# A change to a kernel

A Trainium2 kernel in Tile for eight cores. Each change is traced through the code before it is run; then its result is given, and at the end why.

## The inputs

From the reference program:

~~~python
D_MODEL = 1024
BATCH = 1
SEQ = 256
DEPTH = 2
HEAD_DIM = 64
A_HEADS = 4
A_WIDTH = A_HEADS * HEAD_DIM
B_WIDTH = 256
SHORT_CONV = 3
C_WIDTH = 256
CONF_CONV = 31
D_Q_HEADS = 8
D_KV_HEADS = 2
D_GROUP = D_Q_HEADS // D_KV_HEADS
D_WIDTH = D_Q_HEADS * HEAD_DIM
D_KV_WIDTH = D_KV_HEADS * HEAD_DIM
WINDOW = 128
Q_BLOCK = 128
N_BRANCH = 4
REL_BUCKETS = 32
REL_MAX_DIST = 128
PLE_DIM = 256
D_FF = 2816
EPS = 1e-6
NEG_INF = -1e30
A_QKV_END = 3 * A_WIDTH
A_F_END = A_QKV_END + A_HEADS
B_END = A_F_END + 3 * B_WIDTH
C_END = B_END + 2 * C_WIDTH
D_END = C_END + D_WIDTH + 2 * D_KV_WIDTH
N_IN = D_END + N_BRANCH * D_MODEL
kernel_name = 'hybrid_gated_parallel_mixer'
_drawn_inputs = setup_float32
def setup_float32(seed: int = 0) -> dict:
    key = jax.random.key(0)
    ks = iter(jax.random.split(key, 48))
    def nrm(shape, scale):
        return scale * jax.random.normal(next(ks), shape, jnp.float32)
    def gain(shape):
        return 1.0 + nrm(shape, 0.05)
    D, F = D_MODEL, D_FF
    return {
        'x': nrm((BATCH, SEQ, D), 1.0),
        'p': nrm((DEPTH, BATCH, SEQ, PLE_DIM), 1.0),
        'ffn1_norm_pre': gain((DEPTH, D)),
        'ffn1_w_gu': nrm((DEPTH, D, 2 * F), D ** -0.5),
        'ffn1_w_down': nrm((DEPTH, F, D), F ** -0.5),
        'ffn1_norm_post': gain((DEPTH, D)),
        'mix_norm_pre': gain((DEPTH, D)),
        'w_in': nrm((DEPTH, D, N_IN), D ** -0.5),
        'b_forget': 3.0 + nrm((DEPTH, A_HEADS), 1.0),
        'b_gate': nrm((DEPTH, N_BRANCH * D), 0.1),
        'conv_short': nrm((DEPTH, SHORT_CONV, B_WIDTH), SHORT_CONV ** -0.5),
        'conv_dw': nrm((DEPTH, CONF_CONV, C_WIDTH), CONF_CONV ** -0.5),
        'conv_dw_bias': nrm((DEPTH, C_WIDTH), 0.02),
        'conv_ln_gain': gain((DEPTH, C_WIDTH)),
        'conv_ln_bias': nrm((DEPTH, C_WIDTH), 0.02),
        'attn_sinks': nrm((DEPTH, D_Q_HEADS), 0.5),
        'rel_bias': nrm((REL_BUCKETS, D_Q_HEADS), 0.5),
        'w_br_a': nrm((DEPTH, A_WIDTH, D), A_WIDTH ** -0.5),
        'w_br_b': nrm((DEPTH, B_WIDTH, D), B_WIDTH ** -0.5),
        'w_br_c': nrm((DEPTH, C_WIDTH, D), C_WIDTH ** -0.5),
        'w_br_d': nrm((DEPTH, D_WIDTH, D), D_WIDTH ** -0.5),
        'w_o': nrm((DEPTH, D, D), D ** -0.5),
        'mix_norm_post': gain((DEPTH, D)),
        'ffn2_norm_pre': gain((DEPTH, D)),
        'ffn2_w_gu': nrm((DEPTH, D, 2 * F), D ** -0.5),
        'ffn2_w_down': nrm((DEPTH, F, D), F ** -0.5),
        'ffn2_norm_post': gain((DEPTH, D)),
        'ple_norm_gate': gain((DEPTH, D)),
        'w_ple_gate': nrm((DEPTH, D, D), D ** -0.5),
        'w_ple': nrm((DEPTH, PLE_DIM, D), PLE_DIM ** -0.5),
        'ple_norm_post': gain((DEPTH, D)),
    }
def setup_float32(seed=0):
    import zlib
    import numpy as np
    out = dict(_drawn_inputs(seed))
    spreads = {}
    factors = {'conv_dw_bias': 2.863, 'conv_ln_bias': 6.015, 'attn_sinks': 8.0, 'ple_norm_gate': 6.13}
    for name, (base, spread) in spreads.items():
        noise = np.random.default_rng([zlib.crc32(name.encode()), seed]).standard_normal(out[name].shape)
        drawn = base * np.exp(spread * noise) if base else spread * noise
        out[name] = __import__('jax').numpy.asarray(drawn.astype(out[name].dtype))
    for name, factor in factors.items():
        out[name] = (out[name] * factor).astype(out[name].dtype)
    return out
def setup_inputs():
    return {k: jnp.asarray(v).astype(jnp.bfloat16) for k, v in setup_float32(0).items()}
~~~

## The kernel

This version passes the check below. Parts that the changes do not touch are left out, as marked.

~~~python
import math
import numpy as np
import ml_dtypes
import concourse.bass as bass
from concourse import mybir
BF = mybir.dt.bfloat16
F32 = mybir.dt.float32
I32 = mybir.dt.int32
ALU = mybir.AluOpType
AF = mybir.ActivationFunctionType
AX = mybir.AxisListType
ALL = ("core_a", "core_b", "hbm")
D = 1024
FL = 352
A_F = 768
B0 = 772
C0 = B0 + 768
D0 = C0 + 512
G0 = D0 + 768
# ... lines 20 to 27 stand in the diff
        "ffn2_w_down": (None, ALL, None),
        "w_o": (None, ALL, None),
        "w_br_a": (None, None, ALL),
# ... lines 31 to 39 left out
def _consts():
    ident = np.eye(128, dtype=np.float32)
    j = np.arange(128)[:, None]
    kk = np.arange(256)[None, :]
# ... lines 44 to 65 left out
    return np.concatenate([ident, tri, mask, dm, oh, cj, sel], axis=1).astype(ml_dtypes.bfloat16)
def kernel(tc, ins, outs):
    nc = tc.nc
    V, S, P, T, SP = nc.vector, nc.scalar, nc.gpsimd, nc.tensor, nc.sync
    GROUPS = [list(range(8))]
    out = outs[0]
    from contextlib import ExitStack
    ctx = ExitStack()
    cst = ctx.enter_context(tc.tile_pool(name="cst", bufs=1))
    wp = ctx.enter_context(tc.tile_pool(name="wp", bufs=1))
# ... lines 76 to 82 stand in the diff
    pid = SP.partition_id()
    S.preload_act_table_set("natural_log_exp_and_others")
    xs = cst.tile([32, 1024], BF, name="xs")
    for h in range(2):
        SP.dma_start(out=xs[16 * h:16 * h + 16, :], in_=ins["x"][0, bass.ds(pid * 16 + 128 * h, 16), :])
    tab = nc.inline_tensor(_consts(), name="ktab")
    cid = cst.tile([128, 128], BF, name="cid")
    S.dma_start(out=cid[:], in_=tab[:, 0:128])
    grow0 = cst.tile([16, 128], BF, name="grow0")
    S.dma_start(out=grow0[:], in_=ins["ffn1_norm_pre"].rearrange("l (c p) -> (l c) p", p=128))
    ident = cid[:]
    cn = cst.tile([128, 1184], BF, name="cn")
    P.dma_start(out=cn[:, 128:1184], in_=tab[:, 128:1184])
    tri, cmask = cn[:, 128:384], cn[:, 384:512]
    dmask = cn[:, 512:544]
# ... lines 98 to 103 stand in the diff
        for v in out.shape:
            n *= v
        cost = n * x / 330e3
        acc = 0.0
        if len(bulk) >= 6:
            for prev, c in reversed(bulk):
                acc += c
                if acc >= WINDOW:
                    tc.add_manual_dep(d.ins, prev.ins.name,
                                      mybir.DependencyInfo(mybir.DependencyClass.Sync, mybir.DependencyReason.DATA),
# ... lines 114 to 119 stand in the diff
        for o, c in ((0, 0), (352, 2816)):
# ... lines 121 to 132 stand in the diff
        def lw(dst, n, off):
            ld(t[:, :, dst:dst + n], src[:, :, bass.ds(off, n)], 2.2)
        lw(T3, 32, pid * 32 + C0)
        lw(T3 + 32, 32, pid * 32 + (C0 + 256))
        lw(T3 + 64, 32, pid * 32 + (B0 + 256))
        lw(T3 + 96, 32, pid * 32 + (B0 + 512))
        lw(QK1, 64, pid * 64 + D0)
# ... lines 140 to 154 stand in the diff
        ld(t[:, 4:6, :], ins["w_br_a"][L].rearrange("(q b) n -> q b n", b=2))
        ld(t[:, 6:8, :], ins["w_br_b"][L].rearrange("(q b) n -> q b n", b=2))
        ld(t[:, 8:10, :], ins["w_br_c"][L].rearrange("(q b) n -> q b n", b=2))
        wbr[L] = t
# ... lines 159 to 176 stand in the diff
        def __init__(self, banks):
            self.free = [0.0, 0.0, 0.0]
            self.tasks, self.ev, self.seq = [], {}, 0
            self.banks = [0.0] * banks
        def add(self, gen, t, prio, parent=None):
            task = dict(gen=gen, t=t, prio=prio, req=None, parent=parent, kids=0, seq=self.seq, val=None)
            self.seq += 1
            self.tasks.append(task)
            self.step(task)
        def step(self, task):
            while True:
                try:
                    req = task["gen"].send(task["val"])
                except StopIteration:
                    self.tasks.remove(task)
                    p = task["parent"]
                    if p is not None:
                        p["kids"] -= 1
                        p["t"] = max(p["t"], task["t"])
                        if p["kids"] == 0:
                            p["req"] = ("go",)
                    return
                task["val"] = None
# ... lines 200 to 205 stand in the diff
                    task["req"] = ("join",)
                    task["kids"] = len(req[1])
                    for g in req[1]:
                        pr = task["prio"]
                        if isinstance(g, tuple):
                            g, pr = g[0], pr + g[1]
                        self.add(g, task["t"], pr, task)
                    return
                elif k == "give":
                    self.banks.append(task["t"])
                else:
                    task["req"] = req
                    return
        def start(self, task):
            r = task["req"]
            if r[0] == "join":
                return None
            if r[0] == "go":
                return task["t"]
            if r[0] == "wait":
# ... lines 226 to 232 stand in the diff
                for task in self.tasks:
                    s0 = self.start(task)
                    if s0 is None:
                        continue
                    key = (s0, task["prio"], task["t"], task["seq"])
                    if best is None or key < best[0]:
                        best = (key, task)
                assert best is not None, [(k["req"], k["seq"]) for k in self.tasks]
                (s0, _, _, _), task = best
                r = task["req"]
                task["t"] = s0
                if r[0] == "bank":
                    self.banks.remove(min(self.banks))
                    task["val"] = pb.tile([128, 512], F32, name="bank")
# ... lines 247 to 252 stand in the diff
    def act(n=128, ps=0):
        return (ACT_, 0.10 + n / 1200.0 + 0.02 * ps)
    def dve(n=128):
        return (DVE_, 0.07 + n / 960.0)
    BANK, GIVE = ("bank",), ("give",)
    EX = (2.6, 1.5)
    ones = cst.tile([128, 128], BF, name="ones")
    V.memset(ones[:], 1.0)
    onesD = cst.tile([128, 128], BF, name="onesD")
    V.memset(onesD[:], 1.0 / 256)
    nJ = cst.tile([128, 128], BF, name="nJ")
    V.memset(nJ[:], -1.0 / 256)
    epsb = cst.tile([128, 1], F32, name="epsb")
# ... lines 266 to 276 stand in the diff
        V.memset(t[:], 0.0)
        x4s.append(t)
        t = cst.tile([96, 264], BF, name=f"x3{L}")
        V.memset(t[:], 0.0)
        x3s.append(t)
        for h in range(2):
            t = cst.tile([128, 2, 128], BF, name=f"vp{L}{h}")
            V.memset(t[:], 0.0)
            vps[L, h] = t
    def gain(i, L):
        if i == 0:
            return g0[:, 8 * L:8 * L + 8].unsqueeze(2).broadcast_to([128, 8, 16])
        return gt[:, i, L, :].unsqueeze(2).broadcast_to([128, 8, 16])
    def bc(r, n=16):
        return r[:].unsqueeze(1).broadcast_to([128, 8, n])
    def ag(h, dst, src, pattern="R p f -> S p R f", sizes=None):
        with tc.collective(replica_groups=GROUPS, shared_outs=[dst], sems=1, stream=f"h{h}") as cc:
            (recv,) = cc.sems
            inc = cc.remote_dma_broadcast_einops(dst, src, remote_sem=recv, repeat=pattern, sizes=sizes)
            cc.wait_inc(recv, inc, acquire=[dst])
    def a2a(h, dst, src):
        with tc.collective(replica_groups=GROUPS, shared_outs=[dst], sems=1, stream=f"h{h}") as cc:
            (recv,) = cc.sems
            inc = cc.remote_dma_broadcast_einops(dst, src, remote_sem=recv, rearrange="R p S f -> S p R f")
            cc.wait_inc(recv, inc, acquire=[dst])
    hs = [None, None]
    def rstd(s, sq, o, n=16):
# ... lines 304 to 313 left out
    def pre_norm(h, gi, L, s, o, dst):
        hv = hs[h]
        sq = ap2.tile([128, 8, 16], BF, name=f"sq{h}")
        hg = ap2.tile([128, 8, 16], F32, name=f"hg{h}")
        yield act()
        S.activation(sq[:], hv[:], AF.Square)
        yield dve()
        V.tensor_tensor(hg[:], hv[:], gain(gi, L), ALU.mult)
        r = yield from rstd(s, sq, o)
        yield dve()
        first[h] = V.tensor_tensor(dst, hg[:], bc(r), ALU.mult)
    def gather_u(h, gi, L, s, o):
        u = ap2.tile([128, 8, 16], BF, name=f"u{h}")
        yield from pre_norm(h, gi, L, s, o, u[:])
        U = ap2.tile([128, 8, 8, 16], BF, name=f"U{h}", tag=f"U{h}")
        ag(h, U[:].rearrange("p r c t -> p r (c t)"), u[:].rearrange("p c t -> p (c t)"))
        yield ("set", ("U", h))
        yield ("lat", EX[L])
        return U
    def reduce_post(h, sA, gi, L, f):
        rv = ap2.tile([128, 8, 128], BF, name=f"rv{h}", tag=f"rv{h}")
        a2a(h, rv[:], sA[:].rearrange("p s c t -> p s (c t)"))
        yield ("lat", EX[L])
        yield mm(8)
        for r in range(8):
            T.matmul(f[:, 0:128], lhsT=ident, rhs=rv[:, r, :], start=(r == 0), stop=(r == 7))
        fv = f[:, 0:128].rearrange("p (c t) -> p c t", c=8)
        sq = ap2.tile([128, 8, 16], BF, name=f"sq{h}")
        yield act(128, 1)
        S.activation(sq[:], fv, AF.Square)
        fg = ap2.tile([128, 8, 16], F32, name=f"hg{h}")
        yield dve()
        V.tensor_tensor(fg[:], fv, gain(gi, L), ALU.mult)
        r = yield from rstd(f, sq, 128)
        t = ap2.tile([128, 8, 16], F32, name=f"pt{h}")
        yield dve()
        V.tensor_tensor(t[:], fg[:], bc(r), ALU.mult)
        hn = hp.tile([128, 8, 16], F32, name=f"h{h}")
        yield dve()
# ... lines 353 to 410 stand in the diff
            S.activation(e[0:n, :], e[0:n, :], AF.Ln, bias=1.0)
            yield act(w)
# ... lines 413 to 430 stand in the diff
    lng = cst.tile([128, 2, 2, 2], BF, name="lng")
    r4 = cst.tile([1, 4], BF, name="r4")
    rel = cst.tile([33, 1], BF, name="rel")
    V.memset(rel[32:33, :], 1.0)
    ps_ = cst.tile([32, 2, 256], BF, name="ps_")
    def small_loads_sp():
        for L in range(2):
            SP.dma_start(out=srow[4 * L:4 * L + 4, :],
                         in_=ins["b_gate"][L, :].rearrange("(b n) -> b n", b=4)[:, bass.ds(pid * 128, 128)])
        SP.dma_start(out=r4[:, 2:4], in_=ins["b_forget"].rearrange("l h -> h l")[bass.ds(pid // 2, 1), :])
        for L in range(2):
# ... lines 442 to 446 left out
    for L in range(2):
# ... lines 448 to 455 left out
    for L in range(2):
# ... lines 457 to 461 left out
    def small_loads(a, b, after=None):
# ... lines 463 to 468 left out
    st = cst.tile([128, 32], F32, name="st")
    cdw, csh, bm = [], [], []
    lnn = cst.tile([128, 2, 2, 2], F32, name="lnn")
    lnp = cst.tile([128, 2, 2, 2], F32, name="lnp")
    sc4 = cst.tile([128, 4], F32, name="sc4")
    pT = cst.tile([128, 2, 2, 32], BF, name="pT")
# ... lines 475 to 487 left out
    def prep_mix():
# ... lines 489 to 509 left out
        S.dma_start(out=scr[:].rearrange("(q i) -> q i", i=384), in_=tz[:])
        base = cst.tile([128, 256], BF, name="bmb")
        S.dma_start(out=base[:], in_=scr[127:127 + 128 * 383].rearrange("(q i) -> q i", i=383)[:, 0:256])
        for L in range(2):
# ... lines 514 to 528 left out
        for L in range(2):
# ... lines 530 to 534 left out
            bm.append(t)
        yield ("set", "prep")
    def prep_p():
        b = yield BANK
        yield mm(4, 32)
        for L in range(2):
            for k in range(2):
                o = 32 * (2 * L + k)
                T.matmul(b[:, o:o + 32], lhsT=ps_[:, L, 128 * k:128 * k + 128], rhs=cid[0:32, 0:32], start=True, stop=True)
# ... lines 544 to 550 stand in the diff
            for k in range(2):
                T.matmul(b[:, 32 * m:32 * m + 32], lhsT=wpl[L][:, k, 128 * m:128 * m + 128], rhs=pT[:, L, k, :],
                         start=(k == 0), stop=(k == 1))
        bv = b[:, 0:256].rearrange("p (c t) -> p c t", c=8)
        sq = ap2.tile([128, 8, 32], BF, name="sqp")
        yield act(256)
        S.activation(sq[:], bv, AF.Square)
        pg = ap2.tile([128, 8, 32], F32, name="pgp")
        yield dve(256)
        V.tensor_tensor(pg[:], bv, gt[:, 7, L, :].unsqueeze(2).broadcast_to([128, 8, 32]), ALU.mult)
        r = yield from rstd(b, sq, 256, 32)
        t = cst.tile([128, 8, 32], F32, name=f"pn{L}")
        yield dve(256)
        V.tensor_tensor(t[:], pg[:], bc(r, 32), ALU.mult)
        yield GIVE
# ... lines 566 to 571 stand in the diff
        K = (h, L)
        nk = 128 * (h + 1)
        tb = yield BANK
        qb = yield BANK
        vb = yield BANK
        uc = ap2.tile([128, 8, 128], BF, name=f"uc{h}", tag=f"rv{h}")
# ... lines 578 to 581 left out
        kTs[h], lhs_[h] = kT, lh
        gth = ap2.tile([128, 4, 128], BF, name=f"gth{h}")
# ... lines 584 to 606 stand in the diff
            yield dve(512)
# ... lines 608 to 626 stand in the diff
                S.activation(e[:, 256 * q:256 * q + 256], e[:, 256 * q:256 * q + 256], AF.Ln, bias=1.0)
            for q in range(2):
                yield act(256)
                S.activation(gth[:].rearrange("p g t -> p (g t)")[:, 256 * q:256 * q + 256],
                             e[:, 256 * q:256 * q + 256], AF.Exp, scale=-1.0)
        def br_c():
            yield ("wait", ("T3", K))
            yield ("wait", "prepc")
            if h == 1:
                yield ("wait", ("glu", (0, L)))
# ... lines 637 to 650 left out
            cb = yield BANK
# ... lines 652 to 661 left out
            for s in range(2):
                T.matmul(cb[:, 128 * s:128 * s + 128], lhsT=cJ,
                         rhs=Yc[:, s, :], start=True, stop=False)
                T.matmul(cb[:, 128 * s:128 * s + 128], lhsT=nJ[:], rhs=Yc[:, 1 - s, :], start=False, stop=True)
            sqc = ap2.tile([128, 2, 128], BF, name=f"sqc{h}")
            yield act(256, 1)
            S.activation(sqc[:].rearrange("p s t -> p (s t)"), cb[:, 0:256], AF.Square)
            yield mm(2)
            for s in range(2):
                T.matmul(cb[:, 256:384], lhsT=onesD[:], rhs=sqc[:, s, :], start=(s == 0), stop=(s == 1))
            rb = ap2.tile([128, 128], F32, name=f"rb{h}")
            yield act(128, 1)
# ... lines 674 to 698 stand in the diff
            if h == 1:
                yield ("wait", ("xb", (0, L)))
            cgs = ap2.tile([32, 128], F32, name=f"cgs{h}")
            yield act(128, 1)
            S.copy(cgs[:], tb[64:96, 0:128])
            c = 128 * h + 2
            yield dve()
            V.tensor_tensor(x3[0:32, c:c + 128], cgs[:], tb[96:128, 0:128], ALU.mult)
            for j in range(1, 3):
                yield dve(64)
# ... lines 709 to 717 stand in the diff
            T.matmul(yps[0:32, 128:256], lhsT=csh[L][:], rhs=x3[:, 128 * h:128 * h + 128], start=True, stop=True)
            ybt = ap2.tile([32, 128], BF, name=f"ybt{h}")
            yield dve()
            V.tensor_tensor(ybt[:], yps[0:32, 128:256], bgs[:], ALU.mult)
            yield mm(1)
            T.matmul(yps[:, 0:128], lhsT=selB, rhs=ybt[:], start=True, stop=False)
            yield ("set", ("B", K))
        def qk():
            yield ("wait", ("K", K))
            yield act(128, 1)
            S.activation(qT[:], qb[:, 0:128], AF.Copy, scale=0.125)
            yield act(128, 1)
            S.copy(kT[:], qb[:, 128:256])
# ... lines 731 to 740 stand in the diff
            e = sm.tile([128, 1], F32, name="lf_e")
            yield act(8)
            S.activation(e[:], zm[:], AF.Exp)
            y = sm.tile([128, 1], F32, name="lf_y")
            yield act(8)
            S.activation(y[:], e[:], AF.Ln, bias=1.0)
            nlf = sm.tile([128, 1], F32, name="lf_n")
            yield dve(8)
            V.scalar_tensor_tensor(nlf[:], nz[:], 0.0, y[:], ALU.max, ALU.add)
            yield dve()
            V.tensor_scalar(lh[:, 0, :], ones[:], nlf[:], None, ALU.mult)
            yield dve()
            V.scalar_tensor_tensor(lh[:, 1, :], ones[:], nlf[:], lh[:, 0, :], ALU.mult, ALU.subtract)
# ... lines 754 to 764 stand in the diff
            yield ("wait", "prep" if br == "d" else ("lh", K))
            s = yield BANK
            x = 0 if br == "d" else 1
            if br == "d":
                n = nk + 1
                yield mm(3 * (h + 1))
                T.matmul(s[:, 0:n], lhsT=ident, rhs=bm[L][:, 256 - nk:257], start=True, stop=False)
            else:
                n = nk
# ... lines 774 to 785 left out
            pr = ap2.tile([128, 257], BF, name=f"pr{br}{h}")
# ... lines 787 to 806 left out
            yield ("wait", ("vp", K))
            yield ("wait", ("B", K) if br == "d" else ("D", K))
# ... lines 809 to 822 left out
        def free_qv():
            yield ("wait", ("xb", K))
            yield ("wait", ("glu", K))
            yield GIVE
            for k in ("vp", "lh", "B"):
                yield ("wait", (k, K))
            yield GIVE
        m4 = ap2.tile([128, 4, 128], BF, name=f"m4{h}")
        m1 = ap2.tile([128, 128], BF, name=f"m1{h}")
        bbs = {}
# ... lines 833 to 853 stand in the diff
        yield ("fork", [(pe(), 0), (ucopy(), 0), (br_c(), -1), (qk(), 0), (vv(), 0), (vcopy(), 0), (br_b(), 0), (attn(), 0),
                        (gates2(), 5), (free_qv(), 0), (fin(), 0)])
        bb = bbs["c"]
        yield mm(2)
# ... lines 858 to 882 stand in the diff
        S.activation(tg[:], pe[:], AF.Exp, scale=-1.0)
        yield mm(2)
        for e in range(2):
            T.matmul(b[:, 256 + 128 * e:384 + 128 * e], lhsT=tg[:, 128 * e:128 * e + 128], rhs=ident, start=True, stop=True)
        t = ap2.tile([128, 8, 16], F32, name=f"pt{h}")
        tv = b[:, 256:512].rearrange("p (e j t) -> p e j t", e=2, j=4)
        yield ("wait", f"pn{L}")
        for e in range(2):
            yield dve(64)
            V.tensor_tensor(t[:].rearrange("p (j e) t -> p e j t", e=2)[:, e], tv[:, e, :, 0:16],
                            pn[L][:, :, 16 * h:16 * h + 16].rearrange("p (j e) t -> p e j t", e=2)[:, e], ALU.mult)
        yield GIVE
        hn = hp.tile([128, 8, 16], F32, name=f"h{h}")
        yield dve()
        V.tensor_tensor(hn[:], hs[h][:], t[:], ALU.add)
        hs[h] = hn
    ident = cid[:]
# ... lines 900 to 917 stand in the diff
        ob = [None, None]
        ob[0] = yield BANK
        ob[1] = yield BANK
        yield mm(8)
        for c in range(8):
            T.matmul(ob[c // 4][0:16, 128 * (c % 4):128 * (c % 4) + 128], lhsT=hb[:, c, :], rhs=ident, start=True, stop=True)
        ot = ap2.tile([16, 1024], BF, name=f"ot{h}", tag=f"sA{h}")
        yield act(512)
        S.copy(ot[:, 0:512], ob[0][0:16, :])
# ... lines 927 to 929 left out
        yield GIVE
        O = ap2.tile([128, 1024], BF, name=f"O{h}", tag=f"U{h}")
        ag(h, O[:], ot[:], "R t f -> S (R t) f")
        SP.dma_start(out=out[0, 128 * h:128 * h + 128, :], in_=O[:])
    def prep():
        yield ("wait", ("U", 1))
        small_loads(NPRE, len(small), first[1])
        yield ("lat", 7.0)
        yield from prep_gains()
# ... lines 939 to 947 stand in the diff
        load_gu(2, 0)
        load_dn(2, 0)
# ... lines 950 to 960 left out
    load_dn(1, 0)
    small_loads_sp()
# ... lines 963 to 970 stand in the diff
        T.matmul(xp[:, 32 * c:32 * c + 32], lhsT=xs[:, 128 * c:128 * c + 128], rhs=cid[0:32, 0:32], start=True, stop=True)
    for h in range(2):
        t = hp.tile([128, 8, 16], F32, name=f"h{h}")
        V.tensor_copy(t[:], xp[:, 0:256].rearrange("p (c x) -> p c x", c=8)[:, :, 16 * h:16 * h + 16])
        hs[h] = t
    small_loads(0, NPRE)
# ... lines 977 to 984 stand in the diff
    ctx.close()
~~~

## The check

Each version is built for the chip and then run in the instruction-level simulator with its race detector on. The run must end, and the outputs must be finite and agree with the reference within bounds. A version can fail by a data race, a semaphore race, a deadlock, NaN or inf, wrong values, a read of memory that it has not written, or a refusal by the build. The simulator fills memory that was never written with NaN and refuses most reads of bytes that still belong to an earlier tile. Tile gives a tile its slot at its first write; tiles of one tag take their slots in the order in which the code first writes them, while other ready work may be reordered; a deadlock over slots is found when the kernel is built.

## Change 1, to the kernel above

~~~diff
--- before.py
+++ after.py
@@ -20,8 +20,9 @@
 EPS = 1e-6
 NEG = -1e30
 WINDOW = 2.6
-QK1, QK2, T3, T4, GT, VF = 0, 128, 256, 384, 416, 928
-WIN_N = 928 + 97
+SHARE = 0.72
+QK1, QK2, T3, TV, GT, F1 = 0, 128, 256, 384, 512, 1024
+WIN_N = 1025
 def input_shard_spec():
     return {
         "ffn1_w_down": (None, ALL, None),
@@ -76,7 +77,8 @@
     ap2 = ctx.enter_context(tc.tile_pool(name="act", bufs=1))
     hp = ctx.enter_context(tc.tile_pool(name="hp", bufs=2))
     sm = ctx.enter_context(tc.tile_pool(name="sm", bufs=4))
-    pb = ctx.enter_context(tc.tile_pool(name="pb", bufs=8, space=bass.MemoryType.PSUM))
+    pb = ctx.enter_context(tc.tile_pool(name="pb", bufs=6, space=bass.MemoryType.PSUM))
+    pr_ = ctx.enter_context(tc.tile_pool(name="pr", bufs=1, space=bass.MemoryType.PSUM))
     dr = ctx.enter_context(tc.tile_pool(name="dr", bufs=1, space=bass.MemoryType.DRAM))
     blk = tc.block(name="net", schedule_with_timeline_sim=True)
     blk.__enter__()
@@ -98,6 +100,7 @@
     cJ, selB = cn[:, 928:1056], cn[0:32, 1056:1184]
     wgu, wdn, win, wbr, wo, wpg, wpl = {}, {}, {}, {}, {}, {}, {}
     bulk = []
+    clock, arrive = [3.2], {}
     def ld(out, in_, x=1.0):
         d = SP.dma_start(out=out, in_=in_)
         n = 2
@@ -114,6 +117,7 @@
                                       reason="pace the weight stream")
                     break
         bulk.append((d, cost))
+        clock[0] += cost / SHARE
     def load_gu(f, L):
         t = wp.tile([128, 8, 704], BF, name=f"wgu{f}{L}", tag="wgu", bufs=3)
         src = ins[f"ffn{f}_w_gu"][L].rearrange("(k p) n -> p k n", p=128)
@@ -121,12 +125,14 @@
             for q in range(2):
                 ld(t[:, 4 * q:4 * q + 4, o:o + 352], src[:, 4 * q:4 * q + 4, bass.ds(pid * FL + c, FL)])
         wgu[f, L] = t
+        arrive["gu", f, L] = clock[0]
     def load_dn(f, L):
         t = wp.tile([128, 3, 1024], BF, name=f"wdn{f}{L}", tag="wdn", bufs=3)
         src = ins[f"ffn{f}_w_down"][L]
         ld(t[:, 0:2, :], src[0:256, :].rearrange("(k p) n -> p k n", p=128))
         ld(t[0:96, 2, :], src[256:352, :])
         wdn[f, L] = t
+        arrive["dn", f, L] = clock[0]
     def load_win(L):
         t = wp.tile([128, 8, WIN_N], BF, name=f"win{L}", tag="win")
         src = ins["w_in"][L].rearrange("(k p) n -> p k n", p=128)
@@ -140,15 +146,16 @@
         lw(QK1 + 64, 64, (pid // 2) * 64)
         lw(QK2, 64, (pid // 4) * 64 + (D0 + 512))
         lw(QK2 + 64, 64, (pid // 2) * 64 + 256)
-        lw(VF, 64, (pid // 4) * 64 + (D0 + 640))
-        lw(VF + 64, 32, pid * 32 + 512)
-        lw(VF + 96, 1, (pid // 2) + A_F)
-        lw(T4, 32, pid * 32 + B0)
+        lw(F1, 1, (pid // 2) + A_F)
+        lw(TV + 32, 64, (pid // 4) * 64 + (D0 + 640))
+        lw(TV + 96, 32, pid * 32 + 512)
+        lw(TV, 32, pid * 32 + B0)
         for b in range(4):
             for q in range(2):
                 ld(t[:, 4 * q:4 * q + 4, GT + 128 * b:GT + 128 * b + 128],
                    src[:, 4 * q:4 * q + 4, bass.ds(pid * 128 + (G0 + 1024 * b), 128)], 2.0)
         win[L] = t
+        arrive["win", L] = clock[0]
     def load_mix(L):
         t = wp.tile([128, 10, 128], BF, name=f"wbr{L}")
         ld(t[:, 0:4, :], ins["w_br_d"][L].rearrange("(q b) n -> q b n", b=4))
@@ -159,18 +166,21 @@
         t = wp.tile([128, 1024], BF, name=f"wo{L}")
         ld(t[:], ins["w_o"][L])
         wo[L] = t
+        arrive["wo", L] = clock[0]
     def load_pg(L):
         t = wp.tile([128, 8, 1024], BF, name=f"wpg{L}")
         src = ins["w_ple_gate"][L].rearrange("(k p) n -> p k n", p=128)
         for q in range(8):
             ld(t[:, q:q + 1, :], src[:, q:q + 1, :])
         wpg[L] = t
+        arrive["pg", L] = clock[0]
     def load_pl(L):
         t = wp.tile([128, 2, 1024], BF, name=f"wpl{L}")
         src = ins["w_ple"][L].rearrange("(k p) n -> p k n", p=128)
         for q in range(2):
             ld(t[:, q:q + 1, :], src[:, q:q + 1, :])
         wpl[L] = t
+        arrive["pl", L] = clock[0]
     PE_, ACT_, DVE_ = 0, 1, 2
     HOP = 0.15
     class Order:
@@ -200,6 +210,8 @@
                 k = req[0]
                 if k == "set":
                     self.ev[req[1]] = task["t"]
+                elif k == "prio":
+                    task["prio"] += req[1]
                 elif k == "lat":
                     task["t"] += req[1]
                 elif k == "fork":
@@ -226,7 +238,10 @@
                 return max(task["t"], self.ev[r[1]]) if r[1] in self.ev else None
             if r[0] == "bank":
                 return max(task["t"], min(self.banks)) if self.banks else None
-            return max(task["t"], self.free[r[0]])
+            t = task["t"]
+            if r[0] == PE_ and task.get("pe") == t:
+                t -= HOP
+            return max(t, self.free[r[0]])
         def run(self):
             while self.tasks:
                 best = None
@@ -247,6 +262,7 @@
                 elif r[0] not in ("go", "wait"):
                     self.free[r[0]] = s0 + r[1]
                     task["t"] = s0 + r[1] + HOP
+                    task["pe"] = task["t"] if r[0] == PE_ else None
                 self.step(task)
     def mm(n, cols=128):
         return (PE_, n * (cols / 1950.0 + 0.002))
@@ -266,11 +282,14 @@
     V.memset(epsb[:], EPS)
     gt = cst.tile([128, 8, 2, 8], F32, name="gt")
     g0 = cst.tile([128, 16], F32, name="g0")
-    upad = []
+    upad, sqpad = [], []
     for h in range(2):
         t = cst.tile([128, 8, 32], BF, name=f"upad{h}")
         V.memset(t[:], 0.0)
         upad.append(t)
+        t = cst.tile([128, 8, 32], BF, name=f"sqpad{h}")
+        V.memset(t[:], 0.0)
+        sqpad.append(t)
     x4s, x3s, vps = [], [], {}
     for L in range(2):
         t = cst.tile([128, 288], BF, name=f"x4{L}")
@@ -353,58 +372,77 @@
         V.tensor_tensor(hn[:], hs[h][:], t[:], ALU.add)
         hs[h] = hn
     def norm_gather(h, sA, g1, g2, L):
-        f = yield BANK
-        yield from reduce_post(h, sA, g1, L, f)
-        U = yield from gather_u(h, g2, L, f, 160)
-        yield GIVE
+        yield ("prio", -3)
+        yield from reduce_post(h, sA, g1, L, fb[h])
+        U = yield from gather_u(h, g2, L, fb[h], 160)
+        yield ("prio", 3)
         return U
-    def out_proj(h, lhs, rhs, nk):
+    def out_proj(h, lhs, rhs, nk, last=None, res=None):
         sA = ap2.tile([128, 8, 8, 16], BF, name=f"sA{h}", tag=f"sA{h}")
+        if res is not None:
+            res.append(sA)
+        uid[0] += 1
+        u = uid[0]
+        bk = {}
+        def mmul(c0, m, ks):
+            for k in ks:
+                T.matmul(bk[c0][:, 128 * (m - c0):128 * (m - c0) + 128], lhsT=lhs(m, k), rhs=rhs(k),
+                         start=(k == 0), stop=(k == nk - 1))
+        def pe():
+            groups = ((0, 4), (4, 6), (6, 8))
+            early = set()
+            if last is not None:
+                for c0, c1 in groups:
+                    bk[c0] = yield BANK
+                    yield mm(nk - 1)
+                    mmul(c0, c0, range(nk - 1))
+                yield ("wait", last)
+            for c0, c1 in groups:
+                if last is None:
+                    bk[c0] = yield BANK
+                for m in range(c0, c1):
+                    ks = range(nk - 1, nk) if last is not None and m == c0 else range(nk)
+                    yield mm(len(ks))
+                    mmul(c0, m, ks)
+                yield ("set", (u, c0))
+        left = {0: 1, 4: 1, 6: 2}
+        def evac(b, c0, c1, eng):
+            yield ("wait", (u, b))
+            src = bk[b][:, 128 * (c0 - b):128 * (c1 - b)].rearrange("p (c s t) -> p s c t", c=c1 - c0, s=8)
+            yield act(128 * (c1 - c0)) if eng is S else dve(128 * (c1 - c0))
+            (S.copy if eng is S else V.tensor_copy)(sA[:, :, c0:c1, :], src)
+            left[b] -= 1
+            if left[b] == 0:
+                yield GIVE
+        yield ("fork", [pe(), evac(0, 0, 4, S), evac(4, 4, 6, V), evac(6, 6, 7, V), evac(6, 7, 8, S)])
+        return sA
+    uid = [0]
+    def ffn(h, U, f, L):
+        wg, wd = wgu[f, L], wdn[f, L]
+        hid = ap2.tile([128, 3, 128], BF, name=f"hid{h}")
         uid[0] += 1
         u = uid[0]
         bk = {}
         def pe():
-            for c0, c1 in ((0, 4), (4, 6), (6, 8)):
-                bk[c0] = yield BANK
-                yield mm(nk * (c1 - c0))
-                for m in range(c0, c1):
-                    for k in range(nk):
-                        T.matmul(bk[c0][:, 128 * (m - c0):128 * (m - c0) + 128], lhsT=lhs(m, k), rhs=rhs(k),
-                                 start=(k == 0), stop=(k == nk - 1))
-                yield ("set", (u, c0))
-        def evac(c0, c1, eng):
-            yield ("wait", (u, c0))
-            src = bk[c0][:, 0:128 * (c1 - c0)].rearrange("p (c s t) -> p s c t", c=c1 - c0, s=8)
-            yield act(128 * (c1 - c0)) if eng is S else dve(128 * (c1 - c0))
-            (S.copy if eng is S else V.tensor_copy)(sA[:, :, c0:c1, :], src)
-            yield GIVE
-        yield ("fork", [pe(), evac(0, 4, S), evac(4, 6, V), evac(6, 8, S)])
-        return sA
-    uid = [0]
-    def ffn(h, U, f, L):
-        wg, wd = wgu[f, L], wdn[f, L]
-        gb0 = yield BANK
-        gb1 = yield BANK
-        ub = yield BANK
-        hid = ap2.tile([128, 3, 128], BF, name=f"hid{h}")
-        uid[0] += 1
-        u = uid[0]
-        def pe():
-            for b, o, ms in ((gb0, 0, (0, 1)), (gb1, 0, (2,)), (ub, 352, (0, 1, 2))):
+            yield ("wait", ("gu", f, L))
+            for o, ms in ((0, (0, 1)), (0, (2,)), (352, (0, 1)), (352, (2,))):
+                b = yield BANK
+                bk[o, ms[0]] = b
                 for m in ms:
                     n = 128 if m < 2 else 96
                     c = 128 * (m - ms[0])
-                    yield mm(8)
                     for k in range(8):
+                        if k % 4 == 0:
+                            yield mm(4)
                         T.matmul(b[0:n, c:c + 128], lhsT=wg[:, k, o + 128 * m:o + 128 * m + n],
                                  rhs=U[:, :, k, :], start=(k == 0), stop=(k == 7))
                 yield ("set", (u, o, ms[0]))
-        def el(gb, m, w):
+        def el(m, w):
             n = 128 if m < 2 else 96
             e = ap2.tile([128, w], F32, name=f"fe{h}{m}")
             t = ap2.tile([128, w], F32, name=f"ft{h}{m}")
-            g = gb[0:n, 0:w]
             yield ("wait", (u, 0, m))
+            g = bk[0, m][0:n, 0:w]
             yield act(w, 1)
             S.activation(e[0:n, :], g, AF.Exp, scale=-1.0)
             yield act(w)
@@ -413,18 +451,22 @@
             S.activation(e[0:n, :], e[0:n, :], AF.Exp, scale=-1.0)
             yield dve(w)
             V.tensor_tensor(t[0:n, :], e[0:n, :], g, ALU.mult)
-            yield ("wait", (u, 352, 0))
+            yield GIVE
+            yield ("wait", (u, 352, m))
             yield dve(w)
             V.tensor_tensor(hid[0:n, :, :].rearrange("p m t -> p (m t)")[:, 128 * m:128 * m + w], t[0:n, :],
-                            ub[0:n, 128 * m:128 * m + w], ALU.mult)
-        yield ("fork", [pe(), el(gb0, 0, 256), el(gb1, 2, 128)])
-        yield GIVE
-        yield GIVE
-        yield GIVE
+                            bk[352, m][0:n, 0:w], ALU.mult)
+            yield GIVE
+            yield ("set", (u, "hid", m))
         kk = (128, 128, 96)
-        sA = yield from out_proj(h, lambda m, k: wd[0:kk[k], k, 128 * m:128 * m + 128],
-                                 lambda k: hid[0:kk[k], k, :], 3)
-        return sA
+        def down():
+            yield ("wait", (u, "hid", 0))
+            yield ("wait", ("dn", f, L))
+            return (yield from out_proj(h, lambda m, k: wd[0:kk[k], k, 128 * m:128 * m + 128],
+                                        lambda k: hid[0:kk[k], k, :], 3, (u, "hid", 2), res))
+        res = []
+        yield ("fork", [pe(), el(0, 256), el(2, 128), down()])
+        return res[0]
     grow = cst.tile([128, 128], BF, name="grow")
     srow = cst.tile([32, 128], BF, name="srow")
     V.memset(srow[:], 0.0)
@@ -544,7 +586,10 @@
         yield dve()
         V.tensor_copy(pT[:].rearrange("p l k t -> p (l k t)"), b[:, 0:128])
         yield GIVE
+        yield ("set", "pT")
     def ple_proj(L):
+        yield ("wait", ("pl", L))
+        yield ("wait", "pT")
         b = yield BANK
         yield mm(16, 32)
         for m in range(8):
@@ -566,6 +611,7 @@
         pn[L] = t
         yield ("set", f"pn{L}")
     kTs, lhs_ = {}, {}
+    GO = (0, 1, 3, 2)
     def mixer(h, U, L):
         w = win[L]
         x4, x3 = x4s[L], x3s[L]
@@ -584,23 +630,30 @@
         Yc = ap2.tile([128, 2, 128], BF, name=f"Yc{h}")
         Yd = ap2.tile([128, 8, 128], BF, name=f"Yd{h}")
         yc2 = ap2.tile([128, 2, 128], BF, name=f"yc2{h}")
-        yps_ = {}
+        yps_, fz_ = {}, {}
         def proj(b, o, c0, m):
             for k in range(8):
                 T.matmul(b[0:m, o:o + 128], lhsT=w[:, k, c0:c0 + m], rhs=U[:, :, k, :], start=(k == 0), stop=(k == 7))
         def pe():
-            for nme, b, o, c0, m in (("T3", tb, 0, T3, 128), ("Q", qb, 0, QK1, 128), ("K", qb, 128, QK2, 128)):
-                yield mm(8)
-                proj(b, o, c0, m)
-                yield ("set", (nme, K))
+            yield ("wait", ("win", L))
+            yield mm(8)
+            proj(tb, 0, T3, 128)
+            yield ("set", ("T3", K))
+            yield mm(8)
+            proj(qb, 0, QK1, 128)
             yield ("wait", ("uc", K))
-            yield mm(8, 97)
+            fz = yield BANK
+            fz_[0] = fz
+            yield mm(8, 20)
             for k in range(8):
-                T.matmul(vb[:, 0:97], lhsT=uc[:, k, :], rhs=w[:, k, VF:VF + 97], start=(k == 0), stop=(k == 7))
+                T.matmul(fz[:, 0:1], lhsT=uc[:, k, :], rhs=w[:, k, F1:F1 + 1], start=(k == 0), stop=(k == 7))
+            yield ("set", ("F", K))
             yield mm(8)
-            proj(vb, 128, T4, 32)
+            proj(qb, 128, QK2, 128)
+            yield ("set", ("K", K))
+            yield mm(8)
+            proj(vb, 0, TV, 128)
             yield ("set", ("V", K))
-            yield ("set", ("T4", K))
         def ucopy():
             yield dve(512)
             V.tensor_copy(uc[:, 0:4, :].rearrange("p c (r t) -> p c r t", r=8), U[:, :, 0:4, :].rearrange("p r c t -> p c r t"))
@@ -608,19 +661,19 @@
             V.tensor_copy(uc[:, 4:8, :].rearrange("p c (r t) -> p c r t", r=8), U[:, :, 4:8, :].rearrange("p r c t -> p c r t"))
             yield ("set", ("uc", K))
         def gates():
-            yield ("wait", ("T4", K))
+            yield ("wait", ("V", K))
             gb = yield BANK
             e = ap2.tile([128, 512], F32, name=f"ge{h}")
             for m in range(4):
                 for k in range(8):
                     if k % 2 == 0:
                         yield mm(2)
-                    T.matmul(gb[:, 128 * m:128 * m + 128], lhsT=w[:, k, GT + 128 * m:GT + 128 * m + 128], rhs=U[:, :, k, :],
+                    T.matmul(gb[:, 128 * m:128 * m + 128], lhsT=w[:, k, GT + 128 * GO[m]:GT + 128 * GO[m] + 128], rhs=U[:, :, k, :],
                              start=(k == 0), stop=(k == 7))
             for m in range(4):
                 yield act(128, 1)
                 S.activation(e[:, 128 * m:128 * m + 128], gb[:, 128 * m:128 * m + 128], AF.Exp,
-                             bias=st[:, 4 * L + m:4 * L + m + 1], scale=-1.0)
+                             bias=st[:, 4 * L + GO[m]:4 * L + GO[m] + 1], scale=-1.0)
             yield GIVE
             for q in range(2):
                 yield act(256)
@@ -674,25 +727,21 @@
             S.activation(rb[:], cb[:, 256:384], AF.Ln, bias=epsb[:])
             yield act()
             S.activation(rb[:], rb[:], AF.Exp, scale=-0.5)
-            xc = ap2.tile([128, 2, 128], F32, name=f"xc{h}")
-            yield dve(256)
-            V.tensor_tensor(xc[:], cb[:, 0:256].rearrange("p (s t) -> p s t", s=2),
-                            rb[:].unsqueeze(1).broadcast_to([128, 2, 128]), ALU.mult)
             bbs["c"] = cb
-            ec = ap2.tile([128, 256], F32, name=f"ec{h}")
-            zc = ap2.tile([128, 2, 128], F32, name=f"zc{h}")
-            for s in range(2):
+            def half(i):
+                xc = ap2.tile([128, 128], F32, name=f"xc{h}{i}")
+                yield dve()
+                V.scalar_tensor_tensor(xc[:], cb[:, 128 * i:128 * i + 128], lnp[:, 0, L, i:i + 1], rb[:], ALU.mult, ALU.mult)
+                ec = ap2.tile([128, 128], F32, name=f"ec{h}{i}")
+                yield act(150)
+                S.activation(ec[:], xc[:], AF.Exp, scale=-1.0, bias=lnn[:, 1, L, i:i + 1])
                 yield act()
-                S.activation(ec[:, 128 * s:128 * s + 128], xc[:, s, :], AF.Exp,
-                             scale=lnn[:, 0, L, s:s + 1], bias=lnn[:, 1, L, s:s + 1])
+                S.activation(ec[:], ec[:], AF.Ln, bias=1.0)
+                yield act()
+                S.activation(ec[:], ec[:], AF.Exp, scale=-1.0)
                 yield dve()
-                V.tensor_scalar(zc[:, s, :], xc[:, s, :], lnp[:, 0, L, s:s + 1], lnp[:, 1, L, s:s + 1], ALU.mult, ALU.add)
-            yield act(256)
-            S.activation(ec[:], ec[:], AF.Ln, bias=1.0)
-            yield act(256)
-            S.activation(ec[:], ec[:], AF.Exp, scale=-1.0)
-            yield dve(256)
-            V.tensor_tensor(yc2[:].rearrange("p s t -> p (s t)"), ec[:], zc[:].rearrange("p s t -> p (s t)"), ALU.mult)
+                V.scalar_tensor_tensor(yc2[:, i, :], xc[:], lnp[:, 1, L, i:i + 1], ec[:], ALU.add, ALU.mult)
+            yield ("fork", [half(0), half(1)])
         def br_b():
             yield ("wait", ("T3", K))
             yield ("wait", "prepc")
@@ -709,9 +758,9 @@
                 V.tensor_copy(x3[32 * j:32 * j + 32, c - j:c - j + 128], x3[0:32, c:c + 128])
             yield ("set", ("xb", K))
             bgs = ap2.tile([32, 128], F32, name=f"bgs{h}")
-            yield ("wait", ("T4", K))
+            yield ("wait", ("V", K))
             yield act(128, 1)
-            S.copy(bgs[:], vb[0:32, 128:256])
+            S.copy(bgs[:], vb[0:32, 0:128])
             yps = yield BANK
             yps_[0] = yps
             yield mm(1)
@@ -731,10 +780,11 @@
             yield GIVE
             yield ("set", ("qk", K))
         def vv():
-            yield ("wait", ("V", K))
+            yield ("wait", ("F", K))
             nz = sm.tile([128, 1], F32, name="lf_z")
             yield dve(8)
-            V.tensor_scalar(nz[:], vb[:, 96:97], sc4[:, 2 + L:3 + L], -1.0, ALU.add, ALU.mult)
+            V.tensor_scalar(nz[:], fz_[0][:, 0:1], sc4[:, 2 + L:3 + L], -1.0, ALU.add, ALU.mult)
+            yield GIVE
             zm = sm.tile([128, 1], F32, name="lf_m")
             yield dve(8)
             V.scalar_tensor_tensor(zm[:], nz[:], -1.0, nz[:], ALU.mult, ALU.min)
@@ -754,11 +804,16 @@
             yield ("set", ("lh", K))
         def vcopy():
             yield ("wait", ("V", K))
+            vf = ap2.tile([128, 128], BF, name=f"vf{h}")
+            yield dve()
+            V.tensor_copy(vf[:], vb[:, 0:128])
+            yield mm(1)
+            T.matmul(vb[:, 128:256], lhsT=vf[:], rhs=ident, start=True, stop=True)
             v8 = vp[:].rearrange("k x (p e) -> k x p e", e=8)
             yield dve(64)
-            V.tensor_copy(v8[:, 0, :, 0:4], vb[:, 0:64].rearrange("k (p b) -> k p b", b=4))
+            V.tensor_copy(v8[:, 0, :, 0:4], vb[:, 160:224].rearrange("k (p b) -> k p b", b=4))
             yield dve(32)
-            V.tensor_copy(v8[:, 1, :, 4:6], vb[:, 64:96].rearrange("k (p b) -> k p b", b=2))
+            V.tensor_copy(v8[:, 1, :, 4:6], vb[:, 224:256].rearrange("k (p b) -> k p b", b=2))
             yield ("set", ("vp", K))
         def head(br):
             yield ("wait", ("qk", K))
@@ -833,21 +888,20 @@
         wb = wbr[L]
         def fin():
             yield ("wait", ("Yd", K))
+            yield ("wait", ("wo", L))
             bb = yield BANK
-            for g, lst in ((0, (4, 5)), (1, (6, 7)), (3, (0, 1, 2, 3))):
+            for o, lst in ((0, (4, 5)), (128, (6, 7)), (256, (0, 1, 2, 3))):
                 yield mm(len(lst))
                 for i, b in enumerate(lst):
-                    T.matmul(bb[:, 128 * g:128 * g + 128], lhsT=wb[:, b, :], rhs=Yd[:, b, :], start=(i == 0), stop=(i == len(lst) - 1))
+                    T.matmul(bb[:, o:o + 128], lhsT=wb[:, b, :], rhs=Yd[:, b, :], start=(i == 0), stop=(i == len(lst) - 1))
             yield ("wait", ("gth", K))
-            yield dve(256)
-            V.tensor_tensor(m4[:, 0:2, :], gth[:, 0:2, :], bb[:, 0:256].rearrange("p (g t) -> p g t", g=2), ALU.mult)
-            yield dve()
-            V.tensor_tensor(m4[:, 3, :], gth[:, 3, :], bb[:, 384:512], ALU.mult)
+            yield dve(384)
+            V.tensor_tensor(m4[:, 0:3, :], gth[:, 0:3, :], bb[:, 0:384].rearrange("p (g t) -> p g t", g=3), ALU.mult)
             yield GIVE
             yield dve(64)
             V.tensor_tensor(m4[:, 0, :], m4[:, 0, :], m4[:, 1, :], ALU.add)
             yield dve(64)
-            V.tensor_tensor(m4[:, 0, :], m4[:, 0, :], m4[:, 3, :], ALU.add)
+            V.tensor_tensor(m4[:, 0, :], m4[:, 0, :], m4[:, 2, :], ALU.add)
         def gates2():
             yield from gates()
             yield ("set", ("gth", K))
@@ -858,25 +912,47 @@
         for i in range(2):
             T.matmul(bb[:, 384:512], lhsT=wb[:, 8 + i, :], rhs=yc2[:, i, :], start=(i == 0), stop=(i == 1))
         yield dve()
-        V.tensor_tensor(m4[:, 2, :], gth[:, 2, :], bb[:, 384:512], ALU.mult)
+        V.tensor_tensor(m4[:, 3, :], gth[:, 3, :], bb[:, 384:512], ALU.mult)
         yield GIVE
         yield dve(64)
-        V.tensor_tensor(m1[:], m4[:, 0, :], m4[:, 2, :], ALU.add)
+        V.tensor_tensor(m1[:], m4[:, 0, :], m4[:, 3, :], ALU.add)
         sA = yield from out_proj(h, lambda m, k: wo[L][:, 128 * m:128 * m + 128], lambda k: m1[:], 1)
         return sA
     def ple(h, L, f):
-        up = upad[h]
-        yield from pre_norm(h, 6, L, f, 160, up[:, :, 0:16])
+        up, sq = upad[h], sqpad[h]
+        hv = hs[h]
+        negr = sm.tile([128, 1], F32, name="ple_n")
         b = yield BANK
-        yield mm(8, 256)
-        for j in range(4):
-            for k in range(8):
-                T.matmul(b[32 * j:32 * j + 32, 0:256], lhsT=up[:, k, :], rhs=wpg[L][:, k, 256 * j:256 * j + 256],
-                         start=(k == 0), stop=(k == 7), tile_position=(0, 32 * j))
+        def stats():
+            yield act()
+            S.activation(sq[:, :, 0:16], hv[:], AF.Square)
+            yield mm(32, 8)
+            for j in range(4):
+                for c in range(8):
+                    T.matmul(f[32 * j:32 * j + 32, 200:201], lhsT=sq[:, c, :], rhs=ones[:, 0:1], start=(c == 0), stop=(c == 7),
+                             tile_position=(0, 32 * j))
+            l = sm.tile([128, 1], F32, name="ple_l")
+            yield act(8)
+            S.activation(l[:], f[:, 200:201], AF.Ln, scale=1.0 / D, bias=epsb[:])
+            r = sm.tile([128, 1], F32, name="ple_r")
+            yield act(8)
+            S.activation(r[:], l[:], AF.Exp, scale=-0.5)
+            yield dve(8)
+            V.tensor_scalar(negr[:], r[:], -1.0, None, ALU.mult)
+        def gate():
+            yield dve()
+            V.tensor_tensor(up[:, :, 0:16], hv[:], gain(6, L), ALU.mult)
+            yield ("wait", ("pg", L))
+            yield mm(8, 256)
+            for j in range(4):
+                for k in range(8):
+                    T.matmul(b[32 * j:32 * j + 32, 0:256], lhsT=up[:, k, :], rhs=wpg[L][:, k, 256 * j:256 * j + 256],
+                             start=(k == 0), stop=(k == 7), tile_position=(0, 32 * j))
+        yield ("fork", [gate(), stats()])
         tg = ap2.tile([128, 256], BF, name=f"tg{h}")
         pe = ap2.tile([128, 256], F32, name=f"pe{h}")
         yield act(256, 1)
-        S.activation(pe[:], b[:, 0:256], AF.Exp, scale=-1.0)
+        S.activation(pe[:], b[:, 0:256], AF.Exp, scale=negr[:])
         yield act(256)
         S.activation(pe[:], pe[:], AF.Ln, bias=1.0)
         yield act(256)
@@ -900,18 +976,18 @@
     first = {}
     def stream(h):
         for L in range(2):
-            f = yield BANK
-            U = yield from gather_u(h, 0, L, f, 0)
-            yield GIVE
+            yield ("prio", -3)
+            U = yield from gather_u(h, 0, L, fb[h], 0)
+            yield ("prio", 3)
             sA = yield from ffn(h, U, 1, L)
             U = yield from norm_gather(h, sA, 1, 2, L)
             sA = yield from mixer(h, U, L)
             U = yield from norm_gather(h, sA, 3, 4, L)
             sA = yield from ffn(h, U, 2, L)
-            f = yield BANK
-            yield from reduce_post(h, sA, 5, L, f)
-            yield from ple(h, L, f)
-            yield GIVE
+            yield ("prio", -3)
+            yield from reduce_post(h, sA, 5, L, fb[h])
+            yield from ple(h, L, fb[h])
+            yield ("prio", 3)
         hb = ap2.tile([128, 8, 16], BF, name=f"hb{h}")
         yield dve()
         V.tensor_copy(hb[:], hs[h][:])
@@ -939,9 +1015,6 @@
         yield ("lat", 2.0)
         yield from prep_mix()
         yield from prep_p()
-    def at(t, gen):
-        yield ("lat", t)
-        yield from gen
     def loads():
         load_win(0)
         load_mix(0)
@@ -963,8 +1036,10 @@
     loads()
     ms = tc.manual_schedule(engines={mybir.EngineType.PE, mybir.EngineType.Activation, mybir.EngineType.DVE})
     ms.__enter__()
-    order = Order(8)
-    xp = pb.tile([128, 512], F32, name="bank")
+    order = Order(6)
+    order.ev.update(arrive)
+    fb = [pr_.tile([128, 512], F32, name=f"fb{h}") for h in range(2)]
+    xp = fb[0]
     T.matmul(xp[:, 256:272], lhsT=grow0[:], rhs=cid[0:16, 0:16], start=True, stop=True)
     V.tensor_copy(g0[:], xp[:, 256:272])
     for c in range(8):
@@ -977,8 +1052,8 @@
     order.add(stream(0), 4.0, 0)
     order.add(stream(1), 4.1, 1)
     order.add(prep(), 0.0, 2)
-    order.add(at(40.0, ple_proj(0)), 0.0, 3)
-    order.add(at(80.0, ple_proj(1)), 0.0, 3)
+    order.add(ple_proj(0), 0.0, 4)
+    order.add(ple_proj(1), 0.0, 4)
     order.run()
     ms.__exit__(None, None, None)
     blk.__exit__(None, None, None)
~~~

### Trace

1. Hunks in order.
 - Constants: SHARE added; T4 and VF replaced by TV=384 and F1=1024; GT=512; WIN_N still 1025.
 - Pools: `pb` from 8 to 6 banks; `pr` holds `fb0`, `fb1`.
 - Loads: `clock`, `arrive` stamps; new column slots in `load_win`.
 - `Order`: "prio" request, back-to-back PE start, `task["pe"]`.
 - `sqpad` tiles, zeroed.
 - `norm_gather`, `out_proj`, `ffn`: `fb[h]`, early K steps, split evacuation, four hidden banks.
 - `ple_proj`: waits on ("pl", L) and "pT".
 - Mixer: `fz` bank, transposed V projection, `vf`, GO gate order, two conv halves, `fin` merge.
 - `ple`: rstd applied through `negr`.
 - `stream`, tail: fixed banks, `Order(6)`, `order.ev.update(arrive)`.

2. Weight columns. TV spans 384..511: `lw(TV, 32, ...B0)` fills 384:416, `TV + 32` fills 416:480 (D values), `TV + 96` fills 480:512 (A values). GT fills 512:1024, and F1 is column 1024 of 1025. Nothing overlaps, and every column that is read has a load.

3. Does the transposed V land where the readers look? `proj(vb, 0, TV, 128)` puts feature f on partition f. `S.copy(bgs[:], vb[0:32, 0:128])` therefore takes the B0 features. `vcopy` casts all of it to `vf`, and `T.matmul(vb[:, 128:256], lhsT=vf[:], rhs=ident...)` gives token rows with feature f at column 128+f. D values are then at 160:224 and A values at 224:256, exactly the slices read. The extra bf16 cast repeats one made on the old way into `vp`. The transposing matmul has start=True in a bank whose columns 0:128 may still be read by `bgs`; the Trainium skill's PSUM page says the start flag clears status bits and not data, and Tile serialises engines on one bank.

4. `fz`: all 128 token rows of column 0 are written by 8 matmuls, and `vv` reads `fz_[0][:, 0:1]` after ("F", K), then gives. `vb` is given by `free_qv` after "vp", "lh" and "B", which covers both `vb` readers: `vcopy` sets "vp", and `bgs` precedes "B". `qb` is given in `qk`, `tb` after "xb" and "glu". Four banks are taken and four given.

5. `out_proj` with `last`. For each of banks 0, 4, 6, `mmul(c0, c0, range(2))` opens the group of m=c0 with k=0,1. Could another start in the same bank clear its bits before k=2? In the second loop m=c0 comes first with `range(2, 3)`, which adds k=2 without start; only then does m=c0+1 start with k=0. Each bank has one open group at a time. First trip m=0: k=2. Middle m=4: k=2, then m=5: k=0,1,2. Last m=7: k=0,1,2. The early steps read `hid` planes 0 and 1, both written by `el(0, 256)` before (u,"hid",0); plane 2 follows the `last` wait.

6. Evacuation: `left = {0: 1, 4: 1, 6: 2}`, so bank 6 is given once, after both V (chunk 6) and S (chunk 7). The slice `128 * (c0 - b)` is 0 and 128. ScalarE and VectorE reading one bank would collide on the chip, but Tile orders same-bank pairs of engines. `sA` is covered over 0:8.

7. `ffn` banks: keys (0,0), (0,2), (352,0), (352,2). `el(0)` reads [0,0] and [352,0], `el(2)` reads [0,2] and [352,2], with n=96 and w=128 for the latter. Each gives twice, so four taken and four given. `res` is assigned before the fork that starts `down`, and `out_proj` appends `sA` at once; `res[0]` is defined at the return. Event keys (u,"hid",m), (u,o,m) and (u,c0) do not coincide.

8. Can six banks starve the trace-time ordering? Two FFNs: `pe` asks for its fourth bank before hid 0 exists, so `down` does not overtake its own producer; two `down` tasks need 3+3=6. Two mixers hold 3+3 at the start; `tb` is freed by "glu" and "xb", neither needing another bank in the lines shown, so `fz` can get one, then `qb` returns. If `cb` takes the first freed bank, the second `tb` still serves `fz`. Later holdings include `cb`, `yps`, `s`, `gb` and `bb` per stream; the rest of `head` and `attn` is left out, so the full peak cannot be formed. This stays a residual risk, ending in the assert or a slot cycle.

9. Events. `order.ev.update(arrive)` comes after `loads()`, and the loaders set "gu", "dn", "win", "wo", "pg", "pl" under the names waited for. The body of `loads` is partly left out, but the old code already indexed all these weight tiles. These waits only shape trace order; the real DMA dependency is Tile's.

10. `ple_proj(0)` and `(1)` lose the 40/80 offsets and share `sqp`, `pgp` with one slot each. Could they interleave so that one is written before the other's reader? They are separated by ("pl",0) and ("pl",1); the position of the two loads is left out. "pT" comes after `prep_gains` and `prep_mix` in the `prep` task, so `gt` and `pT` are written first. Open only if the two loads are adjacent.

11. `ple` algebra. `up` is now hv times gain, unnormalised; `b` holds rows 32j+t. `stats` sums squares with `lhsT=sq[:, c, :]` (M=32) and a ones column into `f[32*j:32*j+32, 200:201]` for j=0..3, so all 128 rows are written and row 32j+t carries the same token t. `Exp(scale=negr[:])` gives exp(-r·b). Pad rows 16..31 come from zeroed `sqpad`, giving Ln(eps), finite. Column 200 is clear of 0:128, 128.. and 160.. used by `rstd`. Starts in `f` clear bits of closed groups only. All four j share one row tile, so the cross-row-tile bank hazard does not arise.

12. Conv halves: xc = cb·lnp0·rb, ec = exp(-xc + lnn1), result (xc + lnp1)·ec; with `lnn` the negative of `lnp`, as the old pairing implies, this equals the old sigmoid product. Each fused op has one PSUM tensor input. `br_c` joins both halves, so `yc2` is whole before the final matmul.

13. Gates: GO=(0,1,3,2) is used for both columns and bias. Slot 2 is branch d, matching `(256, (0, 1, 2, 3))`; slot 3 is branch c, used with wb 8 and 9. `m4[:, 0:3]` sums slots 0, 1, 2, then 3. Consistent.

14. Fixed banks: 6+2=8. `xp = fb[0]` is read into both `hs` and `g0` before stream 0 rewrites it, an order Tile keeps. SBUF: `sqpad` +1024, `vf` +512, small scalars a few hundred, conv scratch -2048 bytes; no real growth.

15. Weighing: no numeric, indexing or unwritten-read fault is seen. Riskiest new access is the early open group in the out_proj banks, closed by `ks = range(nk - 1, nk) if last is not None and m == c0`. Residual doubt is a deadlock or assert over six banks. The forecast is a pass.

Verdict before the run: it passes the check (chance of passing: 77 in 100).

### Result

The version passed the check.

## Why change 1 passed

A near version read memory that it had not written, or went out of bounds:

~~~text
concourse.bass_interp.WorkerFailure: Worker process crashed during simulation: 1 (exit code 1), 2 (exit code 1), 3 (exit code 1), 4 (exit code 1), 5 (exit code 1), 6 (exit code 1), 7 (exit code 1), 8 (exit code 1)
Worker 1 raised RuntimeError: Attempt to read data for sbuf tensor pT_176 (id: 38) accessed memory that's uninitialized
(The other workers' errors are in this exception's `raised`, and on stderr.)
~~~

From that version to this one:

~~~diff
--- before.py
+++ after.py
@@ -239,5 +239,8 @@
             if r[0] == "bank":
                 return max(task["t"], min(self.banks)) if self.banks else None
-            return max(task["t"], self.free[r[0]])
+            t = task["t"]
+            if r[0] == PE_ and task.get("pe") == t:
+                t -= HOP
+            return max(t, self.free[r[0]])
         def run(self):
             while self.tasks:
@@ -260,4 +263,5 @@
                     self.free[r[0]] = s0 + r[1]
                     task["t"] = s0 + r[1] + HOP
+                    task["pe"] = task["t"] if r[0] == PE_ else None
                 self.step(task)
     def mm(n, cols=128):
@@ -583,6 +587,8 @@
         V.tensor_copy(pT[:].rearrange("p l k t -> p (l k t)"), b[:, 0:128])
         yield GIVE
+        yield ("set", "pT")
     def ple_proj(L):
         yield ("wait", ("pl", L))
+        yield ("wait", "pT")
         b = yield BANK
         yield mm(16, 32)
~~~

The place most easily broken is `ple_proj`, which lost its `at(40.0, ...)` and `at(80.0, ...)` delays. It is now added at time 0.0 and reads `rhs=pT[:, L, k, :]`, while `pT` is written late, by `prep_p`, which `prep` runs after `prep_mix`. The only printed gates are `yield ("wait", ("pl", L))` and `yield ("wait", "pT")`. The first tracks just the arrival stamp of the weights. The second is met by `yield ("set", "pT")`, which stands after the `V.tensor_copy(pT[:]...)` in `prep_p`.

These waits act while `Order` emits code: they make the copy precede the matmul in traced order, and Tile then adds the real dependency. A read traced before any write has no writer to depend on.

The near version lacks the "pT" pair, and its message says a read of `pT_176` was "uninitialized"; the message names no instruction, but the `ple_proj` matmul is the only reader of `pT` that is printed. The near version also lacks the `t -= HOP` rule and the `task["pe"]` stamp that it tests; these shift the modelled start time of PE work, and so may change the traced order, but they put no event between the copy and the matmul. In the kernel before the change the 40 and 80 delays kept the read late: a timing guess, with no event behind it.

On a chip. No chip run of this version is shown, and a pass in the simulator leaves that open.

The trace in hindsight. Step 10 decided it: it notes the lost offsets and closes the read with `"pT" comes after prep_gains and prep_mix`, though it treats this in one clause and step 15 names the `out_proj` group as the riskiest access instead. One false claim, step 12: "Each fused op has one PSUM tensor input". Only the first `scalar_tensor_tensor` of `half` reads PSUM, through `cb`; the second reads `xc` and `ec`, both in SBUF, so the limit of one PSUM input still holds. The pass settles the six-bank doubt of step 8 and the `sqp`/`pgp` doubt of step 10 for this build. Steps 8, 9 and 10 rest partly on left-out lines, and step 12 infers the sign of `lnn`.

To carry over. When a fixed delay on an emitted task is removed or replaced by an event, list every tile the task reads and check that each has an event set after its write, not only the weights.
